# A change to a kernel

A Trainium2 kernel in Tile. Each change is traced through the code before it is run; then its result is given, and at the end why.

## The inputs

From the reference program:

~~~python
D_MODEL = 1024
BATCH = 1
SEQ = 256
DEPTH = 1
CHUNK = 64
MEM_LEN = 256
POOL_GROUPS = 4
POOL_WIDTH = 512
POOL_GROUP_DIM = POOL_WIDTH // POOL_GROUPS
POOL_WINDOWS = (2, 4, 8, 16)
CONV_WIDTH = 512
DW_WIDTH = 31
ATTN_HEADS = 4
ATTN_HEAD_DIM = 128
ATTN_WIDTH = ATTN_HEADS * ATTN_HEAD_DIM
N_BRANCH = 3
COL_POOL = POOL_WIDTH
COL_CONV = COL_POOL + 2 * CONV_WIDTH
COL_Q = COL_CONV + ATTN_WIDTH
IN_COLS = COL_Q + N_BRANCH * D_MODEL
N_EXPERTS = 32
TOP_K = 4
D_FF = D_MODEL
SWIGLU_LIMIT = 7.0
SWIGLU_ALPHA = 1.702
MOE_BLOCK = 256
LN_EPS = 1e-5
DEEPNORM_ALPHA = (2.0 * DEPTH) ** 0.25
DEEPNORM_BETA = (8.0 * DEPTH) ** -0.25
kernel_name = "hybrid_pool_conv_memattn_moe_deepnorm"
_first_inputs = setup_inputs
_narrow_inputs = setup_inputs
~~~

The reference program's inputs, by name, type and shape:

~~~text
x: float32 [1, 256, 1024]
mem: float32 [1, 256, 1024]
mem_ln_g: float32 [1024]
mem_ln_b: float32 [1024]
w_in: float32 [1, 1024, 5120]
b_in: float32 [1, 5120]
pool_w: float32 [1, 4, 128, 128]
pool_scale: float32 [1, 512]
pool_proj: float32 [1, 512, 1024]
conv_dw: float32 [1, 31, 512]
conv_dw_b: float32 [1, 512]
conv_ln_g: float32 [1, 512]
conv_ln_b: float32 [1, 512]
conv_pw: float32 [1, 512, 1024]
conv_pw_b: float32 [1, 1024]
w_kv: float32 [1, 1024, 1024]
attn_o: float32 [1, 512, 1024]
w_out: float32 [1, 1024, 1024]
b_out: float32 [1, 1024]
ln1_g: float32 [1, 1024]
ln1_b: float32 [1, 1024]
router_w: float32 [1, 1024, 32]
router_b: float32 [1, 32]
exp_up: float32 [1, 32, 1024, 2048]
exp_up_b: float32 [1, 32, 2048]
exp_down: float32 [1, 32, 1024, 1024]
exp_down_b: float32 [1, 32, 1024]
ln2_g: float32 [1, 1024]
ln2_b: float32 [1, 1024]
~~~

## The kernel

This version passes the check below. Parts that the changes do not touch are left out, as marked.

~~~python
from contextlib import ExitStack
import concourse.bass as bass
import concourse.tile as tile
from concourse import mybir
from concourse._compat import with_exitstack
F32 = mybir.dt.float32
F32R = mybir.dt.float32r
BF = mybir.dt.bfloat16
I32 = mybir.dt.int32
U32 = mybir.dt.uint32
AF = mybir.ActivationFunctionType
OP = mybir.AluOpType
AX = mybir.AxisListType
D = 1024
T = 256
NT = T // 128
KT = D // 128
NE = 32
TOPK = 4
FF = 1024
SLOT = 2048
RING = 19
TAPS = 31
NF = 34
NCONT = 8
AHEAD = 3
CAP = 64
EPS = 1e-5
ALPHA = 2.0 ** 0.25
LIMIT = 7.0
SWISH = 1.702
SCALE = 128 ** -0.5
V_BIN = 0
V_PSC = 40
V_DW = 44
V_DWB = V_DW + 4 * TAPS
V_CG = V_DWB + 4
V_CB = V_CG + 4
V_PWB = V_CB + 4
V_MG = V_PWB + 8
V_MB = V_MG + 8
V_L1G = V_MB + 8
V_L1B = V_L1G + 8
V_N = V_L1B + 8
@with_exitstack
def trunk(ctx: ExitStack, tc: tile.TileContext, A, out):
    nc = tc.nc
    ctx.enter_context(tc.manual_schedule())
    fix = ctx.enter_context(tc.tile_pool(name="fix", bufs=1))
    ring = ctx.enter_context(tc.tile_pool(name="ring", bufs=1))
    wk = ctx.enter_context(tc.tile_pool(name="wk", bufs=1))
    pspool = ctx.enter_context(tc.tile_pool(name="ps", bufs=1, space=bass.MemoryType.PSUM))
    banks = [0]
    def bank(shape=(128, 512)):
        banks[0] += 1
        return pspool.tile(list(shape), F32, name=f"bank{banks[0]}", tag=f"b{banks[0] % 8}")
    free = list(range(RING))
    counter = [0]
    def take(slot, dt=F32):
        counter[0] += 1
        if isinstance(slot, str):
            return wk.tile([128, SLOT], dt, name=f"r{counter[0]}", tag=slot)
        return ring.tile([128, SLOT], dt, name=f"r{counter[0]}", tag=f"r{slot}")
    def release(slot):
        if not isinstance(slot, str):
            free.append(slot)
    plan = []
    wf = A["w_front"]
    for i in range(NF):
        plan.append(("f", i))
    for e in range(NE):
        for k in range(KT):
            plan.append(("u", e, k))
        for k in range(4):
            plan.append(("d", e, k))
    loaded = {}
    pos = [0]
    def fetch(key, slot):
        t = take(slot)
        if key[0] == "f":
            nc.sync.dma_start(t, wf[key[1]])
        elif key[0] == "u":
            nc.sync.dma_start(t, A["exp_up"][key[1], key[2] * 128:(key[2] + 1) * 128, :])
        else:
            nc.sync.dma_start(
                t.rearrange("p (k n) -> p k n", k=2),
                A["exp_down"][key[1], key[2] * 256:(key[2] + 1) * 256, :].rearrange("(k p) n -> p k n", p=128))
        return t, slot
    early = {("u", 0, 0): "Y", ("u", 0, 1): "A"}
    def pump():
        while pos[0] < len(plan):
            key = plan[pos[0]]
            if key not in early and not free:
                return
            loaded[key] = fetch(key, early[key] if key in early else free.pop(0))
            pos[0] += 1
    def weight(key):
        if key not in loaded:
            pump()
        return loaded[key][0]
    def done(key):
        release(loaded.pop(key)[1])
        pump()
    held = [free.pop() for _ in range(NCONT + 2 * AHEAD)]
    cont = {}
    def hold(name, dt=F32):
        slot = held.pop(0)
        cont[name] = slot
        return take(slot, dt)
    def drop(*names):
        for n in names:
            held.append(cont.pop(n))
    def give(*names):
        for n in names:
            free.append(cont.pop(n))
        pump()
    parts_slots = [(held.pop(), held.pop()) for _ in range(AHEAD)]
    parts = {}
    def cut(hi, lo, src, eng=None):
        nc.scalar.copy(hi, src)
        (eng or nc.vector).tensor_sub(lo, src, hi.bitcast(F32))
    nextp = [1]
    def prep():
        i = nextp[0]
        nextp[0] += 1
        raw = weight(("f", i))
        hs, ls = parts_slots[i % AHEAD]
        h, l = take(hs, F32R), take(ls, F32R)
        cut(h, l, raw, nc.gpsimd if i % 4 == 3 else None)
        parts[i] = (h, l)
        done(("f", i))
    def part(i, k):
        while nextp[0] < min(i + AHEAD, NF):
            prep()
        h, l = parts.pop(i)
        return h.rearrange("p (k n) -> p k n", k=k), l.rearrange("p (k n) -> p k n", k=k)
    def mm3(ps, a, b, first, last):
        nc.tensor.matmul(ps, a[0], b[0], start=first, stop=False)
        nc.tensor.matmul(ps, a[0], b[1], start=False, stop=False)
        nc.tensor.matmul(ps, a[1], b[0], start=False, stop=last)
    xraw = hold("xT")
    xT = xraw.rearrange("p (k t) -> p k t", k=KT)
    w0 = hold("w0")
    HALF = SLOT // 2
# ... lines 145 to 151 left out
    vec = fix.tile([128, V_N], F32, name="vec")
    nc.scalar.dma_start(vec, A["vec"])
    mem = wk.tile([128, NT, D], F32, name="mem", tag="Y")
    nc.scalar.dma_start(mem, A["mem"].rearrange("(b p) d -> p b d", p=128))
    ident = fix.tile([128, 128], F32, name="ident")
    nc.scalar.dma_start(ident, A["ident"])
    tri = fix.tile([128, 128], BF, name="tri")
    ones = fix.tile([128, 128], BF, name="ones")
    sel = fix.tile([96, NE], BF, name="sel")
    onesm = fix.tile([128, 128], F32, name="onesm")
    iota_i = wk.tile([128, 4, CAP], I32, name="iota_i", tag="B")
    iota = fix.tile([128, 4, CAP], F32, name="iota")
    iota_e = fix.tile([128, NE], F32, name="iota_e")
    nc.vector.memset(onesm, 1.0 / 512)
    nc.gpsimd.iota(iota_i, pattern=[[CAP, 4], [1, CAP]], base=1, channel_multiplier=0)
    nc.gpsimd.tensor_copy(iota, iota_i)
    nc.gpsimd.memset(ones, 1.0)
    nc.gpsimd.tensor_scalar(iota_e, iota[:, 0, 0:NE], -1.0, None, op0=OP.add)
    def vcol(i):
        return vec[:, i:i + 1]
    def rsqrt_steps(y, v, t):
        nc.vector.tensor_scalar(t.bitcast(I32), v.bitcast(I32), 1, None, op0=OP.logical_shift_right)
        yield
        nc.vector.tensor_scalar(y.bitcast(I32), t.bitcast(I32), -1.0, float(0x5F3759DF), op0=OP.mult, op1=OP.add)
        yield
        for _ in range(3):
            nc.vector.tensor_mul(t, y, y)
            yield
            nc.vector.scalar_tensor_tensor(t, t, -0.5, v, op0=OP.mult, op1=OP.mult)
            yield
            nc.vector.scalar_tensor_tensor(y, t, 1.5, y, op0=OP.add, op1=OP.mult)
            yield
    def rsqrt(*a):
        for _ in rsqrt_steps(*a):
            pass
    def row_stats(srcs, name):
        st = wk.tile([128, NT, 2, 6], F32, name=name + "st")
        for b, src in enumerate(srcs):
            for n in range(2):
                nc.vector.bn_stats(st[:, b, n, :], src[:, n * 512:(n + 1) * 512])
        return finish_stats(st, name)
    def finish_stats(st, name):
        mv = wk.tile([128, NT, 2], F32, name=name + "mv")
        for b in range(NT):
            nc.vector.bn_aggr(mv[:, b, :], st[:, b])
        r = wk.tile([128, 3, NT], F32, name=name + "r")
        nc.vector.tensor_scalar(r[:, 0, :], mv[:, :, 1], EPS, None, op0=OP.add)
        rsqrt(r[:, 1, :], r[:, 0, :], r[:, 2, :])
        return [(mv[:, b, 0:1], r[:, 1, b:b + 1]) for b in range(NT)]
# ... lines 201 to 213 left out
    def pick(p, k, sl):
        return p[0][:, k, sl], p[1][:, k, sl]
    EV = slice(0, T)
    def cols_unit(i, act_parts, nk=KT, n=2):
        w = part(i, nk)
        out_ = []
        for j in range(0, n, 2):
            ps = bank((128, 2, T))
            for c in range(2):
                for k in range(nk):
                    mm3(ps[:, c, :], pick(w, k, slice((j + c) * 128, (j + c + 1) * 128)), pick(act_parts, k, EV),
                        k == 0, k == nk - 1)
            out_.append(ps)
        return out_
    def taps():
        for cs in ((0, 1), (2, 3)):
            for j in range(TAPS):
                for c in cs:
                    src = hpad[:, c, j:j + T]
                    w = vcol(V_DW + c * TAPS + j)
                    if j == 0:
                        nc.vector.tensor_scalar(acc[:, c, :], src, w, vcol(V_DWB + c), op0=OP.mult, op1=OP.add)
                    else:
                        nc.vector.scalar_tensor_tensor(acc[:, c, :], src, w, acc[:, c, :], op0=OP.mult, op1=OP.add)
                    yield
    conv_steps = taps()
    def conv(n):
        for _ in range(n):
            if next(conv_steps, "end") == "end":
                return
# ... lines 244 to 268 left out
    mraw = wk.tile([128, SLOT], F32, name="memT", tag="D")
# ... lines 270 to 272 left out
        ps = bank((128, 2, T))
# ... lines 274 to 282 left out
    x1 = fix.tile([128, NT, D], F32, name="x1")
    nc.gpsimd.dma_start(x1, A["x"].rearrange("(b p) d -> p b d", p=128))
    row = wk.tile([1, D], F32, name="row", tag="B")
    nc.gpsimd.dma_start(row, A["rows1"][:, 1])
    rw = fix.tile([128, KT, NE], F32, name="rw")
    nc.gpsimd.dma_start(rw, A["router_w"].rearrange("(k p) e -> p k e", p=128))
    rb = fix.tile([128, NE], F32, name="rb")
    nc.gpsimd.dma_start(rb, bass.AP(tensor=A["router_b"].tensor, offset=A["router_b"].offset, ap=[[0, 128], [1, NE]]))
    cons = fix.tile([128, 128 + NE], F32, name="cons")
    nc.gpsimd.dma_start(cons, A["cons"])
    bout = wk.tile([128, D], F32, name="bout", tag="A")
    nc.gpsimd.dma_start(bout, bass.AP(tensor=A["rows1"].tensor, offset=A["rows1"].offset, ap=[[0, 128], [1, D]]))
    ratio = fix.tile([128, 4, 16], F32, name="ratio")
    nc.gpsimd.dma_start(ratio, A["ratio"])
    u = hold("u")[:, :1088].rearrange("p (g t) -> p g t", g=4)
    sums = wk.tile([128, SLOT], F32, name="sums", tag="D")
# ... lines 299 to 302 left out
        ps, = cols_unit(4 + i, xs)
# ... lines 304 to 310 left out
    pw = wk.tile([128, 4, 128], F32, name="pw", tag="A")
# ... lines 312 to 316 left out
        ps, = cols_unit(6 + i, xs)
# ... lines 318 to 337 left out
    def y_parts(src, name):
        t = hold(name, F32R)
        cut(t[:, :1024], t[:, 1024:], src)
        return t[:, :1024].rearrange("p (k t) -> p k t", k=4), t[:, 1024:].rearrange("p (k t) -> p k t", k=4)
    for i in range(2):
        ps, = cols_unit(8 + i, ms)
# ... lines 344 to 346 left out
        ps = bank((128, 2, T))
# ... lines 348 to 359 left out
        ps = bank((128, 2, T))
# ... lines 361 to 367 left out
    ps = bank()
# ... lines 369 to 375 left out
    mxs = wk.tile([128, 4, 2, 2], F32, name="mxs")
    prob = hold("prob").rearrange("p (h b m) -> p h b m", h=4, b=2)
    for h in range(4):
        ps = bank((128, 2, T))
# ... lines 380 to 395 left out
    ebias = fix.tile([96, 3 * FF], BF, name="ebias")
    ebc = wk.tile([128, SLOT], F32, name="ebc", tag="D")
# ... lines 398 to 413 left out
    csn = fix.tile([128, NE], F32, name="csn")
    ps = bank()
    for k in range(KT):
        nc.tensor.matmul(ps[:, 0:NE], onesm, rw[:, k, :], start=k == 0, stop=k == KT - 1)
    nc.vector.tensor_scalar(csn, ps[:, 0:NE], 512.0, None, op0=OP.mult)
    def gates(base, idx, tile_, steps):
        for i in range(4):
            ps, = cols_unit(idx + i, xs)
            for c in range(2):
                m = 2 * i + c
                nc.scalar.activation(tile_[:, m, :], ps[:, c, :], AF.Sigmoid, bias=vcol(V_BIN + base + m))
            conv(steps)
    merged_raw = hold("merged")
    merged = merged_raw.rearrange("p (k t) -> p k t", k=KT)
    def project(idx, y, gate, first, bias, then=None):
        for j in range(2):
            for i, ps in enumerate(cols_unit(idx + j, y, 4, 4)):
# ... lines 431 to 436 left out
                else:
                    nc.vector.tensor_mul(gate[:, mm, :], ps, gate[:, mm, :])
                if not first:
                    nc.vector.tensor_add(merged[:, mm, :], merged[:, mm, :], gate[:, mm, :])
            if then:
# ... lines 442 to 447 left out
    next(bp)
    project(16, yps, merged, True, False)
    drop("yp")
    pTs = wk.tile([128, 2, 2, T], F32, name="pTs", tag="A")
    def prob_t(h):
        ps = bank((128, 2, T))
        for m in range(2):
            for b in range(NT):
                nc.tensor.transpose(ps[:, m, b * 128:(b + 1) * 128], prob[:, h, b, m * 128:(m + 1) * 128], ident)
        nc.scalar.copy(pTs[:, h % 2], ps)
    prob_t(0)
    for h in range(4):
        if h < 3:
            prob_t(h + 1)
        ps = bank((128, 2, T))
# ... lines 463 to 476 left out
    for c in range(4):
        nc.vector.tensor_sub(acc[:, c, :], acc[:, c, :], pm[:, 0, :])
        nc.scalar.activation(sq[:, c, :], acc[:, c, :], AF.Square)
    project(22, yas, ga, False, False)
    drop("ya", "g1")
    var = c1[:, 0:T]
# ... lines 483 to 485 left out
    def norm_steps():
        ps = bank((128, 2, T))
        for c in range(4):
            nc.tensor.matmul(ps[:, 0, :], onesm, sq[:, c, :], start=c == 0, stop=c == 3)
        nc.vector.tensor_scalar(var, ps[:, 0, :], EPS, None, op0=OP.add)
        yield
        yield from rsqrt_steps(rstd, var, scr)
# ... lines 493 to 496 left out
        for c in range(4):
            nc.scalar.activation(sq[:, c, :], acc[:, c, :], AF.Sigmoid, bias=vcol(V_CB + c), scale=vcol(V_CG + c))
            nc.vector.tensor_scalar(acc[:, c, :], acc[:, c, :], vcol(V_CG + c), vcol(V_CB + c), op0=OP.mult,
                                    op1=OP.add)
            yield
        for c in range(4):
# ... lines 503 to 509 left out
    row_b = wk.tile([1, D], F32, name="row_b", tag="B")
# ... lines 511 to 516 left out
    give("acc")
    gh_, gl_ = hold("gh", F32R), hold("gl", F32R)
    def merged_parts(j):
        for i in (2 * j, 2 * j + 1):
            sl = slice(i * 512, (i + 1) * 512)
            cut(gh_[:, sl], gl_[:, sl], merged_raw[:, sl])
    project(28, ycs, gc, False, True, merged_parts)
    drop("yc", "g2")
    give("merged")
    gs = (gh_.rearrange("p (k t) -> p k t", k=KT), gl_.rearrange("p (k t) -> p k t", k=KT))
    free.extend(held)
    held.clear()
    pump()
    lt = wk.tile([128, NT, 128], F32, name="lt", tag="B")
    x1T = wk.tile([128, KT, T], F32, name="x1T", tag="D")
    rt = fix.tile([128, 640], F32, name="rt")
    lg = rt[:, 0:64].rearrange("p (b e) -> p b e", b=2)
    slot = rt[:, 64:128].rearrange("p (b e) -> p b e", b=2)
    gate = rt[:, 128:192].rearrange("p (b e) -> p b e", b=2)
    maskf = rt[:, 192:256].rearrange("p (b e) -> p b e", b=2)
    hot = rt[:, 256:512].rearrange("p (b k e) -> p b k e", b=2, k=TOPK)
    top = rt[:, 512:528].rearrange("p (b k) -> p b k", b=2)
    idx = rt[:, 528:544].bitcast(U32).rearrange("p (b k) -> p b k", b=2)
    idf = rt[:, 544:552].rearrange("p (b k) -> p b k", b=2)
    w4 = rt[:, 552:560].rearrange("p (b k) -> p b k", b=2)
    sm = rt[:, 560:562]
    ng = rt[:, 562:564]
    maskb = fix.tile([128, 2, NE], BF, name="maskb")
    po = [[bank() for _ in range(2)] for _ in range(NT)]
    def w_out(w, i, b, n):
        for k in range(2):
            mm3(po[b][n], pick(gs, 2 * i + k, slice(b * 128, (b + 1) * 128)),
                pick(w, k, slice(n * 512, (n + 1) * 512)), i == 0 and k == 0, i == 3 and k == 1)
    def both(*gens):
        gens = list(gens)
        while gens:
            gens = [g for g in gens if next(g, "end") != "end"]
    st = wk.tile([128, NT, 2, 6], F32, name="l1st")
    mv = wk.tile([128, NT, 2], F32, name="l1mv")
    r1 = wk.tile([128, NT, 4], F32, name="l1r")
    def residual(b, n):
        half = x1[:, b, n * 512:(n + 1) * 512]
        nc.vector.tensor_add(half, po[b][n], half)
        nc.vector.bn_stats(st[:, b, n, :], half)
    def turn(b, i):
        ps = bank((128, 4, 128))
        for k in range(4):
            nc.tensor.transpose(ps[:, k, :], x1[:, b, (4 * i + k) * 128:(4 * i + k + 1) * 128], ident)
        nc.scalar.copy(x1T[:, 4 * i:4 * i + 4, b * 128:(b + 1) * 128], ps)
    def row_norm(b):
        nc.vector.bn_aggr(mv[:, b, :], st[:, b])
        yield
        nc.vector.tensor_scalar(r1[:, b, 0:1], mv[:, b, 1:2], EPS, None, op0=OP.add)
        yield
        yield from rsqrt_steps(r1[:, b, 1:2], r1[:, b, 0:1], r1[:, b, 2:3])
        nc.vector.scalar_tensor_tensor(r1[:, b, 3:4], mv[:, b, 0:1], -1.0, r1[:, b, 1:2], op0=OP.mult, op1=OP.mult)
        yield
        nc.vector.scalar_tensor_tensor(lg[:, b, :], csn, r1[:, b, 3:4], rb, op0=OP.mult, op1=OP.add)
    def normed(b):
        for n in range(2):
            half = x1[:, b, n * 512:(n + 1) * 512]
            nc.scalar.activation(half, half, AF.Identity, bias=r1[:, b, 3:4], scale=r1[:, b, 1:2])
    def logits(b):
        ps = bank()
        for k in range(KT):
            g = k % 4
            nc.tensor.matmul(ps[g * NE:(g + 1) * NE, 0:128], rw[:, k, :], x1T[:, k, b * 128:(b + 1) * 128],
                             start=k < 4, stop=k >= 4)
        nc.scalar.copy(lt[:, b, :], ps[:, 0:128])
        ps = bank()
        nc.tensor.matmul(ps[:, 0:NE], lt[:, b, :], cons[:, 128:], start=True, stop=True)
        return ps
    def chosen(b, ps):
        nc.vector.scalar_tensor_tensor(lg[:, b, :], ps[:, 0:NE], r1[:, b, 1:2], lg[:, b, :], op0=OP.mult, op1=OP.add)
        yield
        nc.vector.max(top[:, b, :], lg[:, b, :])
        yield
        nc.vector.max_index(idx[:, b, :], top[:, b, :], lg[:, b, :])
        yield
        nc.vector.tensor_tensor(hot[:, b], iota_e[:, None, :].to_broadcast([128, TOPK, NE]),
                                idx[:, b, 0:TOPK, None].to_broadcast([128, TOPK, NE]), op=OP.is_equal)
        yield
        with nc.allow_low_precision(reason="at most one of the four terms is 1, the others are 0"):
            nc.vector.tensor_reduce(maskb[:, b, :], hot[:, b].rearrange("p k e -> p e k"), axis=AX.X, op=OP.add)
    for i in range(2):
        w = part(30 + i, 2)
# ... lines 603 to 606 left out
    for b in range(NT):
        for n in range(2):
# ... lines 609 to 613 left out
            if (b, n) == (1, 0):
                for i in range(2):
                    turn(0, i)
    give("gh", "gl")
    for hs, ls in parts_slots:
        free.extend((hs, ls))
    pump()
    turn(1, 0)
# ... lines 622 to 624 left out
    both(row_norm(1), chosen(0, ps0))
    for b in range(NT):
        normed(b)
    ps = bank()
    nc.tensor.matmul(ps[:, 0:32], tri, maskb[:, 0, :], start=True, stop=True)
    both(chosen(1, ps1))
    nc.tensor.matmul(ps[:, 32:64], ones, maskb[:, 0, :], start=True, stop=False)
    nc.tensor.matmul(ps[:, 32:64], tri, maskb[:, 1, :], start=False, stop=True)
    nc.tensor.matmul(ps[:, 64:96], ones, maskb[:, 0, :], start=True, stop=False)
    nc.tensor.matmul(ps[:, 64:96], ones, maskb[:, 1, :], start=False, stop=True)
    nc.vector.scalar_tensor_tensor(slot, ps[:, 0:64].rearrange("p (b e) -> p b e", b=2), 1.0, maskb, op0=OP.add,
                                   op1=OP.mult)
    cnt = fix.tile([1, NE], I32, name="cnt")
    ps_r = ps
    def late_router():
        nc.vector.tensor_scalar(ng, top[:, :, 0], -1.0, None, op0=OP.mult)
        for b in range(NT):
            nc.scalar.activation(w4[:, b, :], top[:, b, 0:TOPK], AF.Exp, bias=ng[:, b:b + 1],
                                 accum_out=sm[:, b:b + 1])
        nc.vector.reciprocal(sm, sm)
        for b in range(NT):
            nc.vector.tensor_scalar(w4[:, b, :], w4[:, b, :], sm[:, b:b + 1], None, op0=OP.mult)
            nc.vector.tensor_tensor(hot[:, b], hot[:, b], w4[:, b, :, None].to_broadcast([128, TOPK, NE]), op=OP.mult)
            nc.vector.tensor_reduce(gate[:, b, :], hot[:, b].rearrange("p k e -> p e k"), axis=AX.X, op=OP.add)
    def residual_rows():
        acc_y = wk.tile([128, NT, D], F32, name="acc_y", tag="Y")
        for b in range(NT):
            nc.gpsimd.tensor_mul(acc_y[:, b, :], x1[:, b, :], gb1[:, 0, :])
            nc.gpsimd.tensor_add(acc_y[:, b, :], acc_y[:, b, :], gb1[:, 1, :])
            nc.gpsimd.tensor_scalar(acc_y[:, b, :], acc_y[:, b, :], ALPHA, 0.0, op0=OP.mult, op1=OP.add)
        return acc_y
    gd = wk.tile([128, SLOT], F32, name="gd", tag="A")
    gl = gd[:, :1024].rearrange("p (i n) -> p i n", i=2)
    dsb = gd[:, 1024:]
    xg = wk.tile([128, KT, 2, CAP], F32, name="xg", tag="B")
    wd_ = wk.tile([128, SLOT], F32, name="wd_", tag="D")
    sg = wd_[:, 0:512]
    act = wd_[:, 512:1024]
    actT = wd_[:, 1024:1536].rearrange("p (c j) -> p c j", c=4)
    gt = wd_[:, 1536:1792]
    actTo = fix.tile([128, 4, 128], F32, name="actTo")
    oh = fix.tile([128, 2, 2, CAP], F32, name="oh")
    gh = fix.tile([128, 2, 2, CAP], F32, name="gh")
    accs = []
    def hots(e):
        io = iota[:, 0, None, :].to_broadcast([128, 2, CAP])
        for b in range(NT):
            nc.vector.tensor_tensor(oh[:, b], io, slot[:, b, e:e + 2, None].to_broadcast([128, 2, CAP]),
                                    op=OP.is_equal)
    def gated(e):
        io = iota[:, 0, None, :].to_broadcast([128, 2, CAP])
        for b in range(NT):
            for s in range(2):
                nc.vector.tensor_scalar(gh[:, b, s], iota[:, 0], slot[:, b, e + s:e + s + 1],
                                        gate[:, b, e + s:e + s + 1], op0=OP.is_equal, op1=OP.mult)
    def rows_of(dst, ps, k):
        nc.scalar.activation(dst, ps, AF.Identity, bias=vcol(V_L1B + k), scale=vcol(V_L1G + k))
    def gather():
        for i in range(2):
            ps = bank((128, 4, 2 * CAP))
            for c in range(4):
                k = 4 * i + c
                for b in range(NT):
                    nc.tensor.matmul(ps[:, c, :], x1[:, b, k * 128:(k + 1) * 128], oh[:, b], start=b == 0,
                                     stop=b == 1)
            for c in range(4):
                rows_of(xg[:, 4 * i + c].rearrange("p s j -> p (s j)"), ps[:, c, :], 4 * i + c)
    def gate_t(dst):
        ps = bank()
        for b in range(NT):
            nc.tensor.transpose(ps[:, b * 128:(b + 1) * 128], gh[:, b], ident)
        nc.scalar.copy(dst, ps[:, 0:T])
    def up(e, rows, last=True):
        psg, psl = bank(), bank()
        bias = sel[:, e:e + 1].to_broadcast([96, CAP])
        outs = [(p[h * 64:h * 64 + 64], (2 * i + h) * 512) for i, p in enumerate((psg, psl)) for h in range(2)]
        for o, n in outs:
            nc.tensor.matmul(o, bias, ebias[:, n:n + 512], start=True, stop=False)
        for k in range(KT):
            w = weight(("u", e, k))
            for o, n in outs:
                nc.tensor.matmul(o, rows(k), w[:, n:n + 512], start=False, stop=k == KT - 1)
            if last:
                done(("u", e, k))
        return psg, psl
    def swiglu(psg, psl):
        nc.vector.tensor_scalar(gl[:, 0], psg, LIMIT, None, op0=OP.min)
        nc.scalar.activation(sg, gl[:, 0], AF.Sigmoid, scale=SWISH)
        nc.vector.tensor_scalar(gl[:, 1], psl, LIMIT, -LIMIT, op0=OP.min, op1=OP.max)
        nc.vector.scalar_tensor_tensor(gl[:, 1], gl[:, 1], 1.0, gl[:, 0], op0=OP.add, op1=OP.mult)
        nc.vector.tensor_mul(act, gl[:, 1], sg)
    def act_t(actT):
        ps = bank((128, 4, 128))
        for c in range(4):
            nc.tensor.transpose(ps[:, c, :], act[:, c * 128:(c + 1) * 128], ident)
        nc.scalar.copy(actT, ps)
    def down(e, actT, last=True):
        psd = bank()
        bias = sel[:, e:e + 1].to_broadcast([96, CAP])
        for h in range(2):
            nc.tensor.matmul(psd[h * 64:h * 64 + 64], bias, ebias[:, 2048 + h * 512:2560 + h * 512], start=True,
                             stop=False)
        for k in range(KT):
            w = weight(("d", e, k // 2)).rearrange("p (k n) -> p k n", k=2)
            for h in range(2):
                nc.tensor.matmul(psd[h * 64:h * 64 + 64], actT[:, k % 4, (k // 4) * 64:(k // 4) * 64 + 64],
                                 w[:, k % 2, h * 512:(h + 1) * 512], start=False, stop=k == KT - 1)
            if last and k % 2:
                done(("d", e, k // 2))
        return psd
    def add(ps, b, h):
        y = accs[0][:, b, h * 512:(h + 1) * 512]
        nc.vector.tensor_add(y, ps, y)
    def scatter():
        for b in range(NT):
            for h in range(2):
                ps = bank()
                nc.tensor.matmul(ps, gt[:, b * 128:(b + 1) * 128], dsb[:, h * 512:(h + 1) * 512], start=True,
                                 stop=True)
                add(ps, b, h)
    xo = sg.rearrange("p (k j) -> p k j", k=KT)
    def more_rows(e, blk, n):
        io = iota[:, blk, None, :].to_broadcast([128, 2, CAP])
        for b in range(NT):
            nc.vector.tensor_scalar(oh[:, b], io, slot[:, b, e:e + 1], None, op0=OP.is_equal)
        for i in range(2):
            ps = bank((128, 4, 2 * CAP))
            for c in range(4):
                k = 4 * i + c
                for b in range(NT):
                    nc.tensor.matmul(ps[:, c, :], x1[:, b, k * 128:(k + 1) * 128], oh[:, b], start=b == 0,
                                     stop=b == 1)
            for c in range(4):
                rows_of(xo[:, 4 * i + c, 0:n], ps[:, c, 0:n], 4 * i + c)
    def more_up(e, blk):
        more_rows(e, blk, CAP)
        ps2 = up(e, lambda k: xo[:, k, :], False)
        swiglu(*ps2)
        act_t(actTo)
    def more_down(e, blk):
        for b in range(NT):
            nc.vector.tensor_scalar(gh[:, b], iota[:, blk, None, :].to_broadcast([128, 2, CAP]), slot[:, b, e:e + 1],
                                    gate[:, b, e:e + 1], op0=OP.is_equal, op1=OP.mult)
        go = gl[:, 1, 0:T]
        gate_t(go)
        psd = down(e, actTo, False)
        nc.scalar.copy(gl[:, 0], psd)
        for b in range(NT):
            for h in range(2):
                ps = bank()
                nc.tensor.matmul(ps, go[h * 64:h * 64 + 64, b * 128:(b + 1) * 128], gl[h * 64:h * 64 + 64, 0],
                                 start=True, stop=True)
                add(ps, b, h)
    def few_up(e):
        more_rows(e, 1, 32)
        psu = bank()
        bias = sel[:, e:e + 1].to_broadcast([96, 32])
        for j in range(4):
            nc.tensor.matmul(psu[j * 32:j * 32 + 32], bias, ebias[:, j * 512:(j + 1) * 512], start=True, stop=False,
                             tile_position=(0, j * 32))
        for k in range(KT):
            w = weight(("u", e, k))
            for j in range(4):
                nc.tensor.matmul(psu[j * 32:j * 32 + 32], xo[:, k, 0:32], w[:, j * 512:(j + 1) * 512], start=False,
                                 stop=k == KT - 1, tile_position=(0, j * 32))
        g, l = gl[0:64, 0], gl[0:64, 1]
        nc.vector.tensor_scalar(g, psu[0:64], LIMIT, None, op0=OP.min)
        nc.scalar.activation(sg[0:64], g, AF.Sigmoid, scale=SWISH)
        nc.vector.tensor_scalar(l, psu[64:128], LIMIT, -LIMIT, op0=OP.min, op1=OP.max)
        nc.vector.scalar_tensor_tensor(l, l, 1.0, g, op0=OP.add, op1=OP.mult)
        nc.vector.tensor_mul(act[0:64], l, sg[0:64])
        ps = bank((128, 4, 64))
        for c in range(4):
            nc.tensor.transpose(ps[:, c, :], act[0:64, c * 128:(c + 1) * 128], ident[0:64, 0:64])
        nc.scalar.copy(actTo[:, :, 0:64], ps)
    def few_down(e):
        gx = act.rearrange("p (n b q) -> p n b q", n=2, b=2)
        nc.vector.memset(act, 0.0)
        io = iota[:, 1, None, 0:32].to_broadcast([128, 2, 32])
        for h in range(2):
            for b in range(NT):
                nc.vector.tensor_scalar(gx[:, h, b].rearrange("p (i n j) -> p i n j", i=2, n=2)[:, :, h, :], io,
                                        slot[:, b, e:e + 1], gate[:, b, e:e + 1], op0=OP.is_equal, op1=OP.mult)
        ps = bank((128, 2, T))
        for h in range(2):
            for b in range(NT):
                nc.tensor.transpose(ps[:, h, b * 128:(b + 1) * 128], gx[:, h, b], ident)
        go = gl[:, 1].rearrange("p (h t) -> p h t", h=2)
        nc.scalar.copy(go, ps)
        psd = bank()
        bias = sel[:, e:e + 1].to_broadcast([96, 32])
        for h in range(2):
            nc.tensor.matmul(psd[h * 32:h * 32 + 32], bias, ebias[:, 2048 + h * 512:2560 + h * 512], start=True,
                             stop=False, tile_position=(0, h * 32))
        for c in range(4):
            for i in range(2):
                k = 4 * i + c
                w = weight(("d", e, k // 2)).rearrange("p (k n) -> p k n", k=2)
                for h in range(2):
                    q = (2 * i + h) * 32
                    nc.tensor.matmul(psd[q:q + 32], actTo[:, c, i * 32:i * 32 + 32],
                                     w[:, k % 2, h * 512:(h + 1) * 512], start=i == 1 and c == 0, stop=c == 3,
                                     tile_position=(0, q))
        nc.scalar.copy(gl[:, 0], psd)
        for b in range(NT):
            for h in range(2):
                ps = bank()
                nc.tensor.matmul(ps, go[:, h, b * 128:(b + 1) * 128], gl[:, 0], start=True, stop=True)
                add(ps, b, h)
    def more(e, blk):
        more_up(e, blk)
        more_down(e, blk)
    def far(n, e):
        with tc.If(n > 2 * CAP):
            more(e, 2)
            with tc.If(n > 3 * CAP):
                more(e, 3)
    def count(e):
        return nc.values_load(cnt[0:1, e:e + 1], min_val=0, max_val=T)
    def load_ring(key):
        loaded[key] = fetch(key, free.pop(0))
    def overflow(e):
        n = count(e)
        with tc.If(n > CAP, preferred_fallthrough_block=False):
            if e == 0:
                for k in range(KT):
                    load_ring(("u", e, k))
                for k in range(4):
                    load_ring(("d", e, k))
            with tc.If(n > CAP + 32) as many:
                more(e, 1)
                far(n, e)
            with many.Else():
                few_up(e)
                few_down(e)
            if e == 0:
                for k in range(KT):
                    free.append(loaded.pop(("u", e, k))[1])
                for k in range(4):
                    free.append(loaded.pop(("d", e, k))[1])
    hots(0)
    gather()
    for e in range(NE):
        par = e % 2
        n = None
        if e == NE - 1:
            r2 = take(free.pop(0))[0:1].rearrange("p (r d) -> p r d", r=2)
            nc.scalar.dma_start(r2, A["rows2"])
            gb = take(free.pop(0)).rearrange("p (r d) -> p r d", r=2)
            for r in range(2):
                nc.gpsimd.partition_broadcast(gb[:, r, :], r2[:, r, :], channels=128)
        if e > 0:
            n = count(e)
            with tc.If(n > CAP, preferred_fallthrough_block=False):
                with tc.If(n > CAP + 32) as many:
                    far(n, e)
                    more_up(e, 1)
                with many.Else():
                    few_up(e)
            if par and e < NE - 1:
                hots(e + 1)
            elif not par:
                gated(e)
        if e == 0:
            late_router()
            gated(e)
        ps2 = up(e, lambda k: xg[:, k, par, :])
        if e == 0:
            nc.vector.tensor_copy(cnt, ps_r[0:1, 64:96])
        swiglu(*ps2)
        if e == 0:
            acc_y = residual_rows()
            accs.append(acc_y)
            give("gb1")
            act_t(actT)
            gate_t(gt)
        else:
            if par == 0:
                scatter()
                gate_t(gt)
            elif e < NE - 1:
                gather()
            act_t(actT)
        if n is not None:
            with tc.If(n > CAP, preferred_fallthrough_block=False):
                with tc.If(n > CAP + 32) as many:
                    more_down(e, 1)
                with many.Else():
                    few_down(e)
        if e == NE - 1:
            overflow(0)
            z = [[bank() for h in range(2)] for b in range(NT)]
            for b in range(NT):
                for h in range(2):
                    nc.tensor.matmul(z[b][h], ident, acc_y[:, b, h * 512:(h + 1) * 512], start=True, stop=False)
        psd = down(e, actT)
        for h in range(2):
            nc.scalar.copy(dsb[par * 64:par * 64 + 64, h * 512:(h + 1) * 512], psd[h * 64:h * 64 + 64])
    st = wk.tile([128, NT, 2, 6], F32, name="l2st")
    for b in range(NT):
        for h in range(2):
            nc.tensor.matmul(z[b][h], gt[:, b * 128:(b + 1) * 128], dsb[:, h * 512:(h + 1) * 512], start=False,
                             stop=True)
            nc.vector.bn_stats(st[:, b, h, :], z[b][h])
    for b, (m, r) in enumerate(finish_stats(st, "l2")):
        for h in range(2):
            sl = slice(h * 512, (h + 1) * 512)
            y = acc_y[:, b, sl]
            nc.vector.scalar_tensor_tensor(y, z[b][h], m, gb[:, 0, sl], op0=OP.subtract, op1=OP.mult)
            nc.vector.scalar_tensor_tensor(y, y, r, gb[:, 1, sl], op0=OP.mult, op1=OP.add)
            nc.sync.dma_start(out[b * 128:(b + 1) * 128, sl], y)
def kernel(**inputs):
    import numpy as np
    import concourse.bacc as bacc
    from concourse.bass_utils import run_bass_kernel_spmd
    I = {k: np.asarray(v) for k, v in inputs.items()}
    w_in, w_kv = I["w_in"][0], I["w_kv"][0]
    def cols(w, *starts):
        w = np.concatenate([w[:, s:s + 128] for s in starts], axis=1)
        return w.reshape(KT, 128, 256).transpose(1, 0, 2).reshape(128, SLOT)
    def krows(w):
        return [w[i * 256:(i + 1) * 256].reshape(2, 128, D).transpose(1, 0, 2).reshape(128, SLOT)
                for i in range(w.shape[0] // 256)]
    def halves(w):
        return [w[:, i * 512:(i + 1) * 512].reshape(4, 128, 512).transpose(1, 0, 2).reshape(128, SLOT)
                for i in range(2)]
    def run_of(w, base, n):
        return [cols(w, base + 256 * i, base + 256 * i + 128) for i in range(n)]
    wf = [cols(w_in, 512 + 128 * c, 1024 + 128 * c) for c in range(4)]
    wf += run_of(w_in, 0, 2) + run_of(w_in, 1536, 2) + run_of(w_kv, 0, 4)
# ... lines 955 to 958 left out
    def per_part(v):
        return v.reshape(-1, 128).T
    dw = I["conv_dw"][0].reshape(TAPS, 4, 128).transpose(2, 1, 0).reshape(128, 4 * TAPS)
    vec = np.concatenate([per_part(I["b_in"][0]), per_part(I["pool_scale"][0]), dw, per_part(I["conv_dw_b"][0]),
                          per_part(I["conv_ln_g"][0]), per_part(I["conv_ln_b"][0]), per_part(I["conv_pw_b"][0]),
                          per_part(I["mem_ln_g"]), per_part(I["mem_ln_b"]),
                          per_part(I["ln1_g"][0]), per_part(I["ln1_b"][0])], axis=1)
    eb = np.concatenate([I["exp_up_b"][0], I["exp_down_b"][0]], axis=1)
    eye = np.eye(128, dtype=np.float32)
    cons = np.zeros((128, 128 + NE), np.float32)
# ... lines 969 to 977 left out
    ins = {
# ... lines 979 to 983 left out
        "ebias": eb.reshape(NE, 6, 512).transpose(1, 0, 2).reshape(6 * NE, 512),
        "exp_up": I["exp_up"][0], "exp_down": I["exp_down"][0], "ident": eye, "cons": cons, "ratio": ratio,
    }
    nc = bacc.Bacc("TRN2", target_bir_lowering=False, num_devices=1)
    arrays, aps = {}, {}
    for name, a in ins.items():
        a = np.ascontiguousarray(a)
        arrays[f"in_{name}_dram"] = a
        aps[name] = nc.dram_tensor(f"in_{name}_dram", a.shape, mybir.dt.from_np(a.dtype), kind="ExternalInput").ap()
    out = nc.dram_tensor("out_0_dram", (T, D), F32, kind="ExternalOutput").ap()
    with tile.TileContext(nc) as tc:
        trunk(tc, aps, out)
    r = run_bass_kernel_spmd(nc, [arrays], core_ids=[0])
    return r.results[0]["out_0_dram"].reshape(1, T, D)
~~~

## The check

Each version is built for the chip and then run in the instruction-level simulator with its race detector on. The run must end, and the outputs must be finite and agree with the reference within bounds. A version can fail by a data race, a semaphore race, a deadlock, NaN or inf, wrong values, a read of memory that it has not written, or a refusal by the build. The simulator fills memory that was never written with NaN and refuses most reads of bytes that still belong to an earlier tile. Tile gives a tile its slot at its first write; tiles of one tag take their slots in the order in which the code first writes them, while other ready work may be reordered; a deadlock over slots is found when the kernel is built.

## Change 1, to the kernel above

~~~diff
--- before.py
+++ after.py
@@ -25,6 +25,7 @@
 NCONT = 8
 AHEAD = 3
 CAP = 64
+LATE = 4
 EPS = 1e-5
 ALPHA = 2.0 ** 0.25
 LIMIT = 7.0
@@ -50,10 +51,11 @@
     ring = ctx.enter_context(tc.tile_pool(name="ring", bufs=1))
     wk = ctx.enter_context(tc.tile_pool(name="wk", bufs=1))
     pspool = ctx.enter_context(tc.tile_pool(name="ps", bufs=1, space=bass.MemoryType.PSUM))
-    banks = [0]
+    banks = [0, 0]
     def bank(shape=(128, 512)):
         banks[0] += 1
-        return pspool.tile(list(shape), F32, name=f"bank{banks[0]}", tag=f"b{banks[0] % 8}")
+        banks[1] += 1
+        return pspool.tile(list(shape), F32, name=f"bank{banks[1]}", tag=f"b{banks[0] % 8}")
     free = list(range(RING))
     counter = [0]
     def take(slot, dt=F32):
@@ -68,11 +70,13 @@
     wf = A["w_front"]
     for i in range(NF):
         plan.append(("f", i))
-    for e in range(NE):
-        for k in range(KT):
-            plan.append(("u", e, k))
-        for k in range(4):
-            plan.append(("d", e, k))
+    for e in range(NE + 1):
+        if e < NE:
+            for k in range(KT):
+                plan.append(("u", e, k))
+        if e > 0:
+            for k in range(4):
+                plan.append(("d", e - 1, k))
     loaded = {}
     pos = [0]
     def fetch(key, slot):
@@ -529,18 +533,18 @@
     pump()
     lt = wk.tile([128, NT, 128], F32, name="lt", tag="B")
     x1T = wk.tile([128, KT, T], F32, name="x1T", tag="D")
-    rt = fix.tile([128, 640], F32, name="rt")
+    rt = fix.tile([128, 528], F32, name="rt")
     lg = rt[:, 0:64].rearrange("p (b e) -> p b e", b=2)
     slot = rt[:, 64:128].rearrange("p (b e) -> p b e", b=2)
     gate = rt[:, 128:192].rearrange("p (b e) -> p b e", b=2)
-    maskf = rt[:, 192:256].rearrange("p (b e) -> p b e", b=2)
-    hot = rt[:, 256:512].rearrange("p (b k e) -> p b k e", b=2, k=TOPK)
-    top = rt[:, 512:528].rearrange("p (b k) -> p b k", b=2)
-    idx = rt[:, 528:544].bitcast(U32).rearrange("p (b k) -> p b k", b=2)
-    idf = rt[:, 544:552].rearrange("p (b k) -> p b k", b=2)
-    w4 = rt[:, 552:560].rearrange("p (b k) -> p b k", b=2)
-    sm = rt[:, 560:562]
-    ng = rt[:, 562:564]
+    hot = rt[:, 192:448].rearrange("p (b k e) -> p b k e", b=2, k=TOPK)
+    top = rt[:, 448:464].rearrange("p (b k) -> p b k", b=2)
+    idx = rt[:, 464:480].bitcast(U32).rearrange("p (b k) -> p b k", b=2)
+    w4 = rt[:, 480:488].rearrange("p (b k) -> p b k", b=2)
+    sm = rt[:, 488:490]
+    ng = rt[:, 490:492]
+    over = rt[0:1, 492:492 + NE]
+    most = rt[0:1, 524:525]
     maskb = fix.tile([128, 2, NE], BF, name="maskb")
     po = [[bank() for _ in range(2)] for _ in range(NT)]
     def w_out(w, i, b, n):
@@ -634,7 +638,7 @@
     nc.tensor.matmul(ps[:, 64:96], ones, maskb[:, 1, :], start=False, stop=True)
     nc.vector.scalar_tensor_tensor(slot, ps[:, 0:64].rearrange("p (b e) -> p b e", b=2), 1.0, maskb, op0=OP.add,
                                    op1=OP.mult)
-    cnt = fix.tile([1, NE], I32, name="cnt")
+    cnt = fix.tile([1, NE + 1], I32, name="cnt")
     ps_r = ps
     def late_router():
         nc.vector.tensor_scalar(ng, top[:, :, 0], -1.0, None, op0=OP.mult)
@@ -662,9 +666,9 @@
     act = wd_[:, 512:1024]
     actT = wd_[:, 1024:1536].rearrange("p (c j) -> p c j", c=4)
     gt = wd_[:, 1536:1792]
-    actTo = fix.tile([128, 4, 128], F32, name="actTo")
+    gh = wd_[:, 1792:].rearrange("p (b s j) -> p b s j", b=2, s=2)
+    actTos = [fix.tile([128, 4, 128], F32, name=f"actTo{i}") for i in range(2)]
     oh = fix.tile([128, 2, 2, CAP], F32, name="oh")
-    gh = fix.tile([128, 2, 2, CAP], F32, name="gh")
     accs = []
     def hots(e):
         io = iota[:, 0, None, :].to_broadcast([128, 2, CAP])
@@ -760,14 +764,14 @@
         more_rows(e, blk, CAP)
         ps2 = up(e, lambda k: xo[:, k, :], False)
         swiglu(*ps2)
-        act_t(actTo)
+        act_t(actTos[e % 2])
     def more_down(e, blk):
         for b in range(NT):
             nc.vector.tensor_scalar(gh[:, b], iota[:, blk, None, :].to_broadcast([128, 2, CAP]), slot[:, b, e:e + 1],
                                     gate[:, b, e:e + 1], op0=OP.is_equal, op1=OP.mult)
         go = gl[:, 1, 0:T]
         gate_t(go)
-        psd = down(e, actTo, False)
+        psd = down(e, actTos[e % 2], False)
         nc.scalar.copy(gl[:, 0], psd)
         for b in range(NT):
             for h in range(2):
@@ -796,7 +800,7 @@
         ps = bank((128, 4, 64))
         for c in range(4):
             nc.tensor.transpose(ps[:, c, :], act[0:64, c * 128:(c + 1) * 128], ident[0:64, 0:64])
-        nc.scalar.copy(actTo[:, :, 0:64], ps)
+        nc.scalar.copy(actTos[e % 2][:, :, 0:64], ps)
     def few_down(e):
         gx = act.rearrange("p (n b q) -> p n b q", n=2, b=2)
         nc.vector.memset(act, 0.0)
@@ -822,7 +826,7 @@
                 w = weight(("d", e, k // 2)).rearrange("p (k n) -> p k n", k=2)
                 for h in range(2):
                     q = (2 * i + h) * 32
-                    nc.tensor.matmul(psd[q:q + 32], actTo[:, c, i * 32:i * 32 + 32],
+                    nc.tensor.matmul(psd[q:q + 32], actTos[e % 2][:, c, i * 32:i * 32 + 32],
                                      w[:, k % 2, h * 512:(h + 1) * 512], start=i == 1 and c == 0, stop=c == 3,
                                      tile_position=(0, q))
         nc.scalar.copy(gl[:, 0], psd)
@@ -831,42 +835,58 @@
                 ps = bank()
                 nc.tensor.matmul(ps, go[:, h, b * 128:(b + 1) * 128], gl[:, 0], start=True, stop=True)
                 add(ps, b, h)
-    def more(e, blk):
-        more_up(e, blk)
-        more_down(e, blk)
-    def far(n, e):
-        with tc.If(n > 2 * CAP):
-            more(e, 2)
-            with tc.If(n > 3 * CAP):
-                more(e, 3)
     def count(e):
         return nc.values_load(cnt[0:1, e:e + 1], min_val=0, max_val=T)
-    def load_ring(key):
-        loaded[key] = fetch(key, free.pop(0))
-    def overflow(e):
+    def arms(n, many, few):
+        with tc.If(n > CAP, preferred_fallthrough_block=False):
+            at = banks[0]
+            with tc.If(n > CAP + 32) as test:
+                many()
+            banks[0] = at
+            with test.Else():
+                few()
+        banks[0] = at
+    def extra_up(e):
+        arms(ns[e], lambda: more_up(e, 1), lambda: few_up(e))
+    def extra_down(e):
+        if e > 0:
+            arms(ns[e], lambda: more_down(e, 1), lambda: few_down(e))
+    def base(e):
+        return 2 * CAP if e else CAP
+    def rest(e):
         n = count(e)
-        with tc.If(n > CAP, preferred_fallthrough_block=False):
-            if e == 0:
-                for k in range(KT):
-                    load_ring(("u", e, k))
-                for k in range(4):
-                    load_ring(("d", e, k))
-            with tc.If(n > CAP + 32) as many:
-                more(e, 1)
-                far(n, e)
-            with many.Else():
-                few_up(e)
-                few_down(e)
-            if e == 0:
-                for k in range(KT):
-                    free.append(loaded.pop(("u", e, k))[1])
-                for k in range(4):
-                    free.append(loaded.pop(("d", e, k))[1])
+        with tc.If(n > base(e)):
+            keys = [("u", e, k) for k in range(KT)] + [("d", e, k) for k in range(4)]
+            kept = {key: loaded[key] for key in keys if key in loaded}
+            for key in keys:
+                if key not in kept:
+                    loaded[key] = fetch(key, free.pop(0))
+            def blocks(blk):
+                more_up(e, blk)
+                more_down(e, blk)
+                if blk < 3:
+                    with tc.If(n > (blk + 1) * CAP):
+                        blocks(blk + 1)
+            blocks(base(e) // CAP)
+            for key in keys:
+                if key not in kept:
+                    free.append(loaded.pop(key)[1])
+    def second(e):
+        psd = down(e, actT)
+        p = e % 2 * 64
+        for h in range(2):
+            nc.scalar.copy(dsb[p:p + 64, h * 512:(h + 1) * 512], psd[h * 64:h * 64 + 64])
     hots(0)
     gather()
+    nc.vector.tensor_copy(cnt[:, 0:NE], ps_r[0:1, 64:96])
+    nc.vector.tensor_scalar(over, ps_r[0:1, 64:96], -2.0 * CAP, 0.0, op0=OP.add, op1=OP.max)
+    nc.vector.tensor_scalar(over[:, 0:1], ps_r[0:1, 64:65], -1.0 * CAP, 0.0, op0=OP.add, op1=OP.max)
+    nc.vector.tensor_reduce(most, over, axis=AX.X, op=OP.max)
+    nc.vector.tensor_copy(cnt[:, NE:NE + 1], most)
+    late_router()
+    ns = {}
     for e in range(NE):
         par = e % 2
-        n = None
         if e == NE - 1:
             r2 = take(free.pop(0))[0:1].rearrange("p (r d) -> p r d", r=2)
             nc.scalar.dma_start(r2, A["rows2"])
@@ -874,52 +894,42 @@
             for r in range(2):
                 nc.gpsimd.partition_broadcast(gb[:, r, :], r2[:, r, :], channels=128)
         if e > 0:
-            n = count(e)
-            with tc.If(n > CAP, preferred_fallthrough_block=False):
-                with tc.If(n > CAP + 32) as many:
-                    far(n, e)
-                    more_up(e, 1)
-                with many.Else():
-                    few_up(e)
-            if par and e < NE - 1:
-                hots(e + 1)
-            elif not par:
-                gated(e)
-        if e == 0:
-            late_router()
-            gated(e)
-        ps2 = up(e, lambda k: xg[:, k, par, :])
-        if e == 0:
-            nc.vector.tensor_copy(cnt, ps_r[0:1, 64:96])
+            ns[e] = count(e)
+        if 0 < e < LATE:
+            extra_up(e)
+        if par and e < NE - 1:
+            hots(e + 1)
+        ps2 = up(e, lambda k: xg[:, k, par, :], e < LATE)
+        extra_down(e - 1)
         swiglu(*ps2)
+        if par and e < NE - 1:
+            gather()
         if e == 0:
             acc_y = residual_rows()
             accs.append(acc_y)
             give("gb1")
-            act_t(actT)
+        if par == 0:
+            gated(e)
+        if e > 0:
+            second(e - 1)
+        act_t(actT)
+        if e >= LATE:
+            extra_up(e)
+            for k in range(KT):
+                done(("u", e, k))
+        if par == 0:
+            if e > 0:
+                scatter()
             gate_t(gt)
-        else:
-            if par == 0:
-                scatter()
-                gate_t(gt)
-            elif e < NE - 1:
-                gather()
-            act_t(actT)
-        if n is not None:
-            with tc.If(n > CAP, preferred_fallthrough_block=False):
-                with tc.If(n > CAP + 32) as many:
-                    more_down(e, 1)
-                with many.Else():
-                    few_down(e)
-        if e == NE - 1:
-            overflow(0)
-            z = [[bank() for h in range(2)] for b in range(NT)]
-            for b in range(NT):
-                for h in range(2):
-                    nc.tensor.matmul(z[b][h], ident, acc_y[:, b, h * 512:(h + 1) * 512], start=True, stop=False)
-        psd = down(e, actT)
+    extra_down(NE - 1)
+    with tc.If(nc.values_load(cnt[0:1, NE:NE + 1], min_val=0, max_val=T) > 0, preferred_fallthrough_block=False):
+        for e in range(NE):
+            rest(e)
+    z = [[bank() for h in range(2)] for b in range(NT)]
+    for b in range(NT):
         for h in range(2):
-            nc.scalar.copy(dsb[par * 64:par * 64 + 64, h * 512:(h + 1) * 512], psd[h * 64:h * 64 + 64])
+            nc.tensor.matmul(z[b][h], ident, acc_y[:, b, h * 512:(h + 1) * 512], start=True, stop=False)
+    second(NE - 1)
     st = wk.tile([128, NT, 2, 6], F32, name="l2st")
     for b in range(NT):
         for h in range(2):
~~~

### Trace

1. Hunks in order.
   - `LATE = 4` is a new constant.
   - `banks = [0, 0]`: tag from `banks[0] % 8`, name from `banks[1]`.
   - `plan` now runs u0, u1, d0, u2, d1, ..., u31, d30, d31.
   - `rt` shrinks to 528 columns; `maskf` and `idf` go, `over` and `most` come.
   - `cnt` gets NE+1 columns.
   - `gh` moves into `wd_[:, 1792:]`; `actTos` holds two tiles.
   - `few_*` and `more_*` use `actTos[e % 2]`.
   - `arms`, `extra_up`, `extra_down`, `rest` and `second` replace `far`, `overflow` and `load_ring`.
   - The expert loop runs the down product one expert late; the tail changes with it.

2. Layout of `rt`. hot 192–448, top 448–464, idx 464–480, w4 480–488, sm 488–490, ng 490–492, over 492–524, most 524–525, all inside 528. `top[:, b, :]` is 8 wide for `max`, and idx likewise. `gh` spans 1792–2048, which is 256 = 2·2·64 columns, and gt ends at 1792. Nothing overlaps. The left-out lines might name `maskf` or `idf`; the printed lines do not, so this closes on what is printed.

3. Space. `gh` (1 KiB) leaves fix and a second actTo (2 KiB) enters; rt loses 448 B. Growth is under 1 KiB, and the total cannot be formed from the printed lines.

4. Is `gh` (tag D, `wd_`) safe against the name `gh` used earlier? `give("gh", "gl")` uses the string key of `cont`, and the tiles there are `gh_` and `gl_`. The last two tiles first written in tag D: x1T, then wd_. The first write into `wd_` now is `swiglu` (sg) in expert 0, or `gated(0)` after it; x1T's last reads are in `logits`, which is earlier. No inversion arises. Tag A: `gd` is first written in `swiglu(0)`, but ("u",0,1) sits in tag A as an early load.

5. Early slots: ("u",0,0) in "Y", ("u",0,1) in "A". They are read in `up(0)` with `last = e < LATE` true, and `done` releases strings as no-ops. `swiglu(0)` then writes `gl` in tag A after `up(0)` has read that weight. acc_y takes "Y" after `up(0)`. That order holds.

6. Ring trace: does the supply deadlock? The ring has 19 slots. With `last=False` for e ≥ 4, the u weights are kept until after `extra_up`. Expert e holds u_e (8). In plan order, d_{e-1} (4) follows u_e, then u_{e+1}. At `up(e)`, u_e is needed: 8 slots. Then `extra_down(e-2+1)`, that is `extra_down(e-1)`, reads d_{e-1} through `down(..., False)` or `few_down`, 4 slots, total 12. `second(e-1)` calls `down` with last=True and frees d_{e-1}. All 12 fit in 19, with 7 of u_{e+1} ahead. Then `done` of u_e frees 8. `weight` calls `pump` and would raise KeyError if nothing were free; at each point the needed keys lie within the first 19 outstanding plan entries, so `weight` never finds one missing.

7. Order of `free` when `pump` takes a slot: `free.pop(0)` gives a slot whose last reader was traced before `done`. Is any released slot still read later? For e < LATE, `extra_up(e)` precedes `up(e)`, which releases; so u_e is live there. For e ≥ LATE, `extra_up(e)` comes after `up(e, ..., False)` and before `done`. `extra_down(e-1)` comes before `second(e-1)`, the releaser of d_{e-1}. For e=31, `extra_down(NE - 1)` comes before `second(NE - 1)`. All readers precede the release.

8. Does a load issued inside an `If` occur? `weight` inside `extra_up` for e < 4 could call `pump` when the key is not in `loaded`, which would put a load in a conditional arm. At `extra_up(1)`, u1 must be loaded. After `up(0)` and `give("gb1")`, u0's six ring slots and gb1's are released, and `pump` runs after each, so 19 ring slots hold u1 (8), d0 (4), u2 (7). For e=2: `second(0)` frees 4, `up(1)` frees 8; u2 is loaded. For e=3 alike. At `extra_down(e-1)`, d_{e-1} follows u_e directly and is loaded by then. `pump` is not entered inside an arm, because `down(..., False)` and `up(..., False)` call no `done`, and `few_up`/`few_down` call `weight` only.

9. Expert 31: `take(free.pop(0))` twice at the top of the iteration needs two free slots. Plan remaining at that moment: after iteration 30, outstanding are d30 (4), u31 (8), d31 (4) = 16, all loaded, with 3 slots free. r2 and gb take two; 1 is left. These taken slots are not returned. Of the two, gb is live to the end.

10. `rest(e)` loads: keys are 12 entries, `kept` holds those in `loaded`. At that point, after the loop, `second(30)` freed d30 (4) and u31 was freed (8). Loaded: d31 (4). Free: 19 − 2 − 4 = 13. `rest(0..30)` needs 12 and returns 12; `rest(31)` needs 8 with d31 kept. It fits. `fetch` writes a new tile in a tag whose earlier tile is finished; releases are generated inside the If. `kept` for e=31 gives d31 with `down(..., False)`, so it remains for `second(31)`. Closed.

11. Coverage of rows. Block 0 main path; block 1 through `extra_*` for e>0 when n > 64: many if n > 96, few if not. `rest` takes n > 128 from block 2 for e>0, and for e=0 n > 64 from block 1. `blocks(blk)`: from 1 with n > 128 → 2, n > 192 → 3; blk 3 stops. `most` is max over max(n−128, 0) and max(n0−64, 0), positive exactly when one `rest` is due. The f32 → int copy of whole counts is exact.

12. Operands of the new counts. `ps_r[0:1, 64:96]` is read by VectorE into SBUF partition 0; one PSUM input each, legal. Who else uses that PSUM tile? `ps_r = ps` is the bank of the slot matmuls. Between it and the copy come `hots(0)` and `gather()`, with two banks; the tag's next tile is eight calls later, so the read precedes reuse. Previously the copy came after `up(0)` (two more), so this is earlier. `tensor_reduce` max on `over` [1,32] to [1,1] f32 is plain.

13. `late_router` still runs before `up(0)`, now ahead of the loop: reads `hot`, `top`, written by `chosen`. It writes `gate`. `gated(0)` follows `swiglu(0)`. `gh` readers: `gate_t`.

14. Scratch between `extra_up(e)` and `more_down`. `extra_up(e)` for e ≥ 4 comes after `act_t(actT)`, so overwriting `act`, `gl`, `sg` (xo) is harmless: `actT` has been copied. For e < 4 it comes before `up(e)`; `act` of expert e−1 was transposed in the previous trip. `actTos[e%2]` written by `extra_up(e)` must live until `extra_down(e)` in trip e+1. For e+1 < 4, `extra_up(e+1)` precedes `extra_down(e)`, writing the other parity. Good. `extra_down(e-1)` follows `up(e)` and precedes `swiglu(e)`; it overwrites `gl`, `act` and `gh`. Is `gh` needed? `gated(e)` for even e occurs after, and `gate_t(gt)` in the same trip. For odd e, gt is already built. `extra_up(e)` at even e ≥ 4 sits between `gated(e)` and `gate_t(gt)`: does it write `gh`? `more_rows` writes `oh`, not `gh`; `few_up` writes none of it. Survives.

15. `oh`: `hots(e+1)` at odd e, then `gather()` after `swiglu`. Between them are `up(e)`, `extra_down(e-1)`: neither writes `oh` (`more_down` writes `gh`, `few_down` writes `act`). `extra_up(e)` for odd e < 4 is before `hots`; for e ≥ 4 after `gather`. Clean.

16. `gather()` at odd e writes all `xg` for e+1 and e+2 after `up(e)` has read parity 1. `more_rows` uses `xo`. Clean. In odd e, xg parity 0 was read by `up(e-1)`. Fine.

17. `dsb`, `gt`, `scatter`. At even e>0: `second(e-1)` writes dsb upper half; dsb lower half came from `second(e-2)` in trip e−1; then `scatter` with the old gt, then `gate_t(gt)`. `second(e-1)` reads `actT` before `act_t(actT)` overwrites it. Trip 2: second(1), scatter of pair (0,1) with gt of gated(0). At the end pair (30,31): second(30) in trip 31, second(31) after z. gt from trip 30. Correct.

18. `accs`: `extra_down(e-1)` does nothing at e=1 (argument 0) and first adds at e=2; acc_y is made in trip 0. `rest` comes before the identity matmuls of z, so its additions count.

19. Banks under `arms`: both arms start from `at`, and `banks[0] = at` afterwards, so the following `bank()` reuses the tags the arms used. Which PSUM tiles are live across an arm? In trip e, `extra_down(e-1)` sits between `up(e)` (psg, psl unread) and `swiglu(e)`. If psg, psl have tags a+1, a+2 and `at` = a+2, `more_down` takes: gate_t 1, psd 1, then 4 = 6 banks: a+3..a+8. Modulo 8 that misses a+1, a+2 (a+9 would collide). `few_down`: ps 1, psd 1, 4 = 6 likewise. Exactly eight tags; safe.

20. Other live tiles: `z` takes four tags after the rests, then `second(31)` one. `rest` resets nothing: banks advance. In `more_up`: 2 + 2 + 1 = 5, nothing is live across. Reuse of a tag after the If means a new tile waits on the release of the arm's tile. The passing code also places tiles of one tag in both arms, with higher numbers, so a tile in Else following one in the If body already occurred whenever counts wrapped.

21. Quadrant and start flags in `few_down`: unchanged apart from the `actTos` name. `actTos[e % 2][:, c, i*32...]` is written 0:64 by `few_up`. If `few_up` ran, `few_down` runs on the same `ns[e]`, since both tests use one register value.

22. Does `ns[e]` live too long? `ns[e]` is loaded at trip e and used in trip e+1; so two loaded values live at once. `rest` loads 32 more plus the final one. Formerly one n was live in a trip. Two to three registers per engine is modest; nested `n` in `rest` adds one. Loads for `rest` occur inside the outer `If`. Nothing printed indicates a shortage.

23. `values_load` of `cnt` at trip 1 reads bytes written by the copy before trip 0; `cnt[:, NE]` written too. `max_val=T` covers most ≤ 192. `e = NE` reads column 32 of 33. In bounds.

24. Uninitialised reads: `scatter` reads full dsb after both halves are written (17). `more_down` reads `gl[h*64.., 0]` written by the full psd copy; psd's two halves are both written. `gate_t` reads `gh` written by the preceding lines in `more_down`. Closed.

25. Weighing. The riskiest access is the arms' bank use with psg and psl pending; six banks from `at` close it, two tags short of a wrap. The next is slot supply for `rest`, closed by 13 free against 12. Left over are the conditional tile releases in nested Ifs, whose handling the Trainium skill does not say. No fault is met; the forecast is a pass.

Verdict before the run: it passes the check (chance of passing: 77 in 100).

### Result

The version passed the check.

## Why change 1 passed

A near version deadlocked:

~~~text
DeadlockException: Deadlock detected!
Tile bank141_3586 (needed by I-3552, BassTileConditionalBlock from kernel.py::841) is waiting for a slot of tag 'b6' of pool 'ps' (bufs=1); all of that tag's slots are held by bank133_3472.
If the tiles on a line above must be live at the same time, raise bufs= for their tag or give some of them another tag.
  line 1004, in kernel: with tile.TileContext(nc) as tc:
~~~

From that version to this one:

~~~diff
--- before.py
+++ after.py
@@ -901,8 +901,8 @@
             hots(e + 1)
         ps2 = up(e, lambda k: xg[:, k, par, :], e < LATE)
+        extra_down(e - 1)
+        swiglu(*ps2)
         if par and e < NE - 1:
             gather()
-        extra_down(e - 1)
-        swiglu(*ps2)
         if e == 0:
             acc_y = residual_rows()
~~~

The weakest place is the bank rotation in an odd trip. `ps2 = up(...)` leaves `psg` and `psl` unread until `swiglu(*ps2)`, and `extra_down(e - 1)` runs between them. Every tag has one slot, and there are eight tags. Counted from `psg` as the first, the pair takes 1 and 2. An arm of `extra_down` takes six (transpose, `psd`, four adds), numbers 3 to 8. All eight tags are used and none repeats, because `gather()` comes after `swiglu(*ps2)`.

In the near version `gather()` stood first and took 3 and 4, so the arm took 5 to 10. Numbers 9 and 10 need the tags of `psg` and `psl`, whose reader `swiglu` follows the conditional block: a cycle. The message fits: bank141, needed by a `BassTileConditionalBlock`, waits for 'b6', held by bank133, eight names earlier. The first such trip is `e = 3`, since `extra_down(0)` does nothing. By then names lead the tag counter by 39 (three `extra_up` of 5 + 4, one `extra_down` of 6 + 6); 133 − 39 = 94, and 94 % 8 = 6. So bank133 is likely `psg`, and bank141 the third add bank of `more_down`.

The rule comes from the code (`bufs=1`, `banks[0] % 8`) and the message.

The trace in hindsight. The deciding step is 19, which counts two pending banks plus six and names the ninth as the collision. Step 25 is false where it says "two tags short of a wrap": 2 + 6 = 8 of eight tags, so none is spare, as step 19 itself has it. The trace did not ask what moving `gather()` would do, though step 16 placed it after `up(e)`.

The pass settles, for the build and for the arms that the simulator ran, step 25's doubt about tile releases in nested Ifs, step 20's placing of one tag's tiles in both arms and step 22's doubt about registers. It settles nothing about the chip. Step 2 rested partly on left-out lines for `maskf` and `idf`; step 22 was partly a guess.

To carry over. When a conditional block is moved between the writer and the reader of PSUM tiles in a one-slot rotating pool and the reader is held behind the block, as under `manual_schedule` here, count the pending tiles, every tile allocated between them and the block, and the block's larger arm if both arms start from the same tag, as in `arms`, or else both arms; the total must not exceed the number of tags.
